# Two-layer transformer forward pass with delta-net, attention, convolution and feed-forward blocks

A Trainium2 kernel in raw Bass, and a series of changes to it. Each change is traced through the code, then its result is given.

Python generators emit closures into one queue per engine, and `play` calls them only after everything has been emitted. Each weight matmul accumulates the products of the rounded part and of the remainder of an activation in the two halves of a PSUM bank, and `raw_sum` adds the halves into SBUF. Tokens of the form (engine, count) become semaphore waits, while rings such as `tv`, `te` and `mbank` hand out buffers together with the tokens that free them. `Stats` sums squares in `SQ[:, 0, :]`, reduces them over the partitions with a matmul against `ones`, and turns the result into a reciprocal root in `RS`. Generators queued with `later` are stepped between matmuls by `flush`, or on demand by `force` when `need` or `get` has to wait.

## The inputs

The reference program's inputs, by name, type and shape:

~~~text
x: float32 [1, 256, 2048]
c: float32 [1, 2048]
positions: int32 [1, 256]
w_ada: float32 [1, 2048, 12288]
b_ada: float32 [1, 12288]
norm_mix: float32 [1, 2048]
norm_ffn: float32 [1, 2048]
w_in: float32 [1, 2048, 9296]
q_a_norm: float32 [1, 512]
kv_a_norm: float32 [1, 512]
w_uq: float32 [1, 512, 1536]
w_ukv: float32 [1, 512, 2048]
w_o_mla: float32 [1, 1024, 2048]
conv_w: float32 [1, 4, 3072]
A_log: float32 [1, 8]
dt_bias: float32 [1, 8]
gdn_norm: float32 [1, 128]
w_o_gdn: float32 [1, 1024, 2048]
w_o: float32 [1, 2048, 2048]
w_gate_up: float32 [1, 2048, 11264]
w_down: float32 [1, 5632, 2048]
final_norm: float32 [2048]
w_in_2: float32 [1, 2048, 5120]
w_dw_2: float32 [1, 31, 1024]
b_dw_2: float32 [1, 1024]
conv_ln_g_2: float32 [1, 1024]
conv_ln_b_2: float32 [1, 1024]
rpb_2: float32 [1, 16, 15, 31]
w_out_2: float32 [1, 2048, 2048]
w_up_2: float32 [1, 2048, 8192]
w_down_2: float32 [1, 8192, 2048]
pre_mix_g_2: float32 [1, 2048]
post_mix_g_2: float32 [1, 2048]
pre_mlp_g_2: float32 [1, 2048]
post_mlp_g_2: float32 [1, 2048]
~~~

## The kernel

This version passes the check below. Parts that the changes do not touch are left out, as marked.

~~~python
import numpy as np
import concourse.bass as bass
from concourse import mybir
from contextlib import ExitStack
T = 256
NRAW, NHL = 5, 3
LAG, EVLAG = 3, 4
AHEAD0, EVLAG0 = 2, 4
N_TILES = 6864
N_ADA = 192
WOUT_ORDER = [8, 9, 10, 11, 12, 13, 14, 0, 1, 2, 3, 4, 5, 6, 7, 15]
ADA_START = 30
ADA_ORDER = (2, 0, 3, 1, 4, 5, 6, 7, 8, 9, 10, 11)
HALF_BLOCKS = 22
EARLY, PAIRS = 8, 0
X_AT, ADALN_AT = 2, 13
COLS = {}
_n = 0
for _name, _w in (("c", 16), ("b_ada", 96), ("norm_mix", 16), ("norm_ffn", 16), ("q_a_norm", 4), ("kv_a_norm", 4),
                  ("conv_w", 96), ("gdn_norm", 1), ("final_norm", 16), ("pre_mix", 16), ("post_mix", 16),
                  ("pre_mlp", 16), ("post_mlp", 16), ("w_dw", 248), ("b_dw", 8), ("ln_g", 8), ("ln_b", 8),
                  ("A_log", 8), ("dt_bias", 8)):
    COLS[_name] = (_n, _w)
    _n += _w
NCOLS = _n
CONSTS = {}
# ... lines 27 to 31 left out
NCONST = _n
def const_array():
    a = np.zeros((128, NCONST), np.float32)
    def put(name, v):
        o, w = CONSTS[name]
        a[:, o:o + w] = v
# ... lines 38 to 59 left out
def program(nc, xT, pos, cols_d, consts_d, wada, wst, bias_d, out, log):
# ... lines 61 to 63 left out
    ALU = mybir.AluOpType
    ACT = mybir.ActivationFunctionType
    AX = mybir.AxisListType.X
    add, sub, mult = ALU.add, ALU.subtract, ALU.mult
    ctx = ExitStack()
    with ctx:
        def sb(name, shape, dt=f32):
            return ctx.enter_context(nc.sbuf_tensor(name, shape, dt))
        RAW = sb("RAW", [128, NRAW, 1024])
        HI = sb("HI", [128, NHL, 1024], f32r)
        LO = sb("LO", [128, NHL, 1024], f32r)
        H1 = sb("H1", [128, 16, 512], f32r)
        H2 = sb("H2", [128, 16, 512], f32r)
        CO = sb("CO", [128, NCOLS])
        CN = sb("CN", [128, NCONST])
        MOD = sb("MOD", [128, 96])
        SC = sb("SC", [128, 256])
        TV = sb("TV", [128, 4, 256])
        TE = sb("TE", [128, 3, 256])
        RS = sb("RS", [128, 3, 256])
        SQ = sb("SQ", [128, 2, 256])
        ADA = sb("ADA", [128, 1024])
        X = sb("X", [128, 16, 256])
# ... lines 87 to 89 left out
        BANK = [ctx.enter_context(nc.psum_tensor(f"BK{i}", [128, 512], f32)) for i in range(8)]
        def sem(name):
            return ctx.enter_context(nc.semaphore(name))
        ENG = ("pe", "act", "dve", "pool", "sp")
# ... lines 94 to 109 left out
        def V(fn, *waits):
            return put("dve", fn, waits)
        def A(fn, *waits):
            return put("act", fn, waits)
        def G(fn, *waits):
            return put("pool", fn, waits)
        def P(fn, *waits):
            return put("pe", fn, waits)
        def D(name, value, fn, *waits):
            flat = []
            for w in waits:
                flat += w if isinstance(w, list) else [w] if w is not None else []
            queue["sp"].append((fn, flat, name))
            return (name, value)
        def now():
            return [(e, count[e]) for e in ("pe", "act", "dve", "pool")]
        def col(name, j=0, w=1):
            return CO[:, COLS[name][0] + j:COLS[name][0] + j + w]
        def cn(name, a=0, b=None):
            o, w = CONSTS[name]
            return CN[:, o + a:o + (w if b is None else b)]
# ... lines 131 to 135 left out
            def get(self):
                while not self.idle:
                    force()
                i = self.idle.pop(0)
                return i, self.items[i], self.free[i]
            def release(self, i, *toks):
                self.free[i] = list(toks)
                assert i not in self.idle
                self.idle.append(i)
# ... lines 145 to 222 left out
        def hi_part(u):
            s = lin_at[u]
            slot = s % NRAW
            hi_tok[u] = A(lambda e: e.activation(HI[:, u % NHL, :], RAW[:, slot, :], ACT.Copy), (f"r{slot}", 16 * (s // NRAW + 1)), unit_pe.get(u - NHL))
# ... lines 227 to 236 left out
        busy = []
        def later(gen, lag=0):
            pending.append([st["tile"] + lag, gen])
        def take(p):
# ... lines 241 to 247 left out
        def flush():
            for p in list(pending):
                if p[0] <= st["tile"] and p in pending and p not in busy:
                    take(p)
# ... lines 252 to 257 left out
        def need(lst, i):
            while lst[i] is None:
                force()
            return lst[i]
        def stagger(gens, width=3):
            active = []
            gens = list(gens)
            while gens or active:
                if gens and len(active) < width:
                    active.append(gens.pop(0))
                for g in list(active):
                    try:
                        next(g)
                    except StopIteration:
                        active.remove(g)
                yield
        def blocks(H, toks, k0, wname, kbase, outs, order=None):
            K = len(toks)
# ... lines 276 to 280 left out
            for c, k in enumerate(order or range(K)):
                for g, (n, evac) in enumerate(outs):
# ... lines 283 to 295 left out
                    if c == K - 1:
                        later(evac(bk, tok, own), st["evlag"])
                    if q == 7:
                        unit_pe[u] = tok
# ... lines 300 to 306 left out
        def block(H, toks, k0, wname, kbase, n, evac):
            return blocks(H, toks, k0, wname, kbase, [(n, evac)])
        def raw_sum(dst, bk, tok, own, *waits, scale=None, part=None):
            i, t, fr = te.get()
            a = A(lambda e: e.activation(t, bk[:, 256:512], ACT.Copy, scale=1.0 if scale is None else scale), tok, fr)
            yield
# ... lines 313 to 317 left out
            else:
                v = V(lambda e: e.scalar_tensor_tensor(dst, bk[:, 0:256], scale, t, mult, add), a, *waits)
            te.release(i, v)
            own[0].release(own[1], v)
            return v
        def split(dst, j, src, tok, *waits, bias=None, scale=None):
            hi, lo = dst[:, j, 0:256], dst[:, j, 256:512]
            if bias is not None:
                a = A(lambda e: e.activation(hi, src, ACT.Identity, bias=bias), tok, *waits)
            else:
                a = A(lambda e: e.activation(hi, src, ACT.Copy, scale=1.0 if scale is None else scale), tok, *waits)
            yield
            if bias is not None:
                return V(lambda e: e.scalar_tensor_tensor(lo, src, bias, hi.bitcast(f32), add, sub), a)
            if scale is not None:
                return V(lambda e: e.scalar_tensor_tensor(lo, src, scale, hi.bitcast(f32), mult, sub), a)
            return V(lambda e: e.tensor_tensor(lo, src, hi.bitcast(f32), sub), a)
        def run_pending():
            while pending:
                force()
        def run(gen):
            for _ in gen:
                pass
        def rsqrt_steps(y, t, src, scale, eps, *waits):
            k = V(lambda e: e.tensor_scalar(t, src, scale, eps, mult, add), *waits)
            yield
            a = A(lambda e: e.activation(y, t, ACT.Ln), k)
            a = A(lambda e: e.activation(y, y, ACT.Exp, scale=-0.5), a)
            yield
            k = V(lambda e: e.tensor_tensor(t, t, y, mult), a)
            k = V(lambda e: e.tensor_tensor(t, t, y, mult), k)
            k = V(lambda e: e.tensor_scalar(t, t, -0.5, 1.5, mult, add), k)
            return V(lambda e: e.tensor_tensor(y, y, t, mult), k)
        def whole(gen):
            while True:
                try:
                    next(gen)
                except StopIteration as end:
                    return end.value
        def rsqrt(*a):
            return whole(rsqrt_steps(*a))
        class Stats:
            def __init__(self, *waits):
                self.last = list(waits)
                self.first = True
                self.done = None
                self.tail = None
                self.n = 0
            def square(self, src, tok, final=False):
                if final:
                    self.tail = A(lambda e: e.activation(SQ[:, 1, :], src, ACT.Square), tok, self.last)
                    self.last = self.last + [self.tail]
                    return self.tail
                if self.first:
                    k = A(lambda e: e.activation(SQ[:, 0, :], src, ACT.Square), tok, self.last)
                    self.first = False
                    self.read = [self.last, self.last]
                else:
                    p = self.n % 2
                    self.n += 1
                    k = A(lambda e: e.activation(B3[:, 6 + p, :], src, ACT.Square), tok, self.read[p])
                    k = G(lambda e: e.tensor_tensor(SQ[:, 0, :], SQ[:, 0, :], B3[:, 6 + p, :], add), k, self.last)
                    self.read[p] = [k]
                self.last = [k]
                return k
            def finish_steps(self, n, eps, *waits, y=None):
                bi, bk, fr = mbank.get()
                def mm(e):
                    r = e.matmul(bk[:, 0:256], cn("ones"), SQ[:, 0, :], start=True, stop=self.tail is None)
                    if self.tail is not None:
                        r = e.matmul(bk[:, 0:256], cn("ones"), SQ[:, 1, :], start=False, stop=True)
                    return r
                m = P(mm, self.last, fr)
                self.done = m
                yield
                v = yield from rsqrt_steps(RS[:, 0, :] if y is None else y, RS[:, 1, :], bk[:, 0:256], 1.0 / n, eps, m, *waits)
                mbank.release(bi, v)
                return v
            def finish(self, *a, **k):
                return whole(self.finish_steps(*a, **k))
        for _ in range(NRAW):
            load_next()
        tk_consts = D("consts", 16, lambda e: e.dma_start(CN[:, :], consts_d))
        PI = B3[:, 1, :].bitcast(i32)
# ... lines 402 to 409 left out
        tk_pos = D("pos", 16, lambda e: e.dma_start(PI, pos.rearrange("(a n) -> a n", a=1).broadcast_to([128, 256])))
        S1 = Stats(tk_x)
        for j in range(16):
            S1.square(X[:, j, :], None)
        for s in range(X_AT, 28):
            proc_next()
        fin = S1.finish_steps(2048, 1e-6)
        next(fin)
        proc_next()
        next(fin)
        proc_next()
        proc_next()
        rs_tok = whole(fin)
        proc_next()
        COS, SIN = B3[:, 2, :], B3[:, 3, :]
        F = B3[:, 4, :]
        Q = B3[:, 5, :]
        rot_tok = [None]
        def rotary():
            k = V(lambda e: e.tensor_copy(F, PI), tk_pos, tk_consts)
            k = V(lambda e: e.tensor_scalar(F, F, cn("invf"), None, mult), k)
            k = V(lambda e: e.tensor_scalar(Q, F, float(1.0 / (2 * np.pi)), 12582912.0, mult, add), k)
            k = V(lambda e: e.tensor_scalar(Q, Q, 12582912.0, None, sub), k)
# ... lines 433 to 442 left out
            PIF = 3.1415925
# ... lines 444 to 449 left out
            rot_tok[0] = A(lambda e: e.activation(COS, Q, ACT.Sin), k, a1)
        def adaln(shift, scale, normname, S_tok, xtoks, out, js, *waits):
            a, b = js[0], js[-1] + 1
            m = [need(mod_tok, 2 * c + j // 8) for c in (shift, scale) for j in (a, b - 1)]
            g = V(lambda e: e.scalar_tensor_tensor(SC[:, 32 + a:32 + b], MOD[:, 16 * scale + a:16 * scale + b], 1.0, col(normname, a, b - a), add, mult),
                  m, tk_cols, *waits)
            def one(j):
                i, t, fr = tv.get()
                k = V(lambda e: e.scalar_tensor_tensor(t, X[:, j, :], SC[:, 32 + j:33 + j], RS[:, 0, :], mult, mult),
                      g, S_tok, xtoks[j], fr)
                yield
                out[j] = yield from split(H1, j, t, k, *waits, bias=MOD[:, 16 * shift + j:16 * shift + j + 1])
                tv.release(i, out[j])
            yield from stagger(one(j) for j in js)
        h_tok = [None] * 16
        for n, _ in enumerate(adaln(0, 1, "norm_mix", rs_tok, [tk_x] * 16, h_tok, range(8))):
            if n < EARLY:
                proc_next()
        HALF = [(j, B2[:, j, :]) for j in range(8)] + [(8, B2[:, 8, :]), (41, B2[:, 9, :])]
# ... lines 469 to 472 left out
        def ev_half(n, dst):
            def f(bk, tok, own):
                half_tok[n] = yield from raw_sum(dst, bk, tok, own)
            return f
# ... lines 477 to 487 left out
        def half_of(n):
            return dict(HALF)[n], need(half_tok, n)
        x_read = now()
        CQ = [X[:, i, :] for i in range(8)]
        KPE = B3[:, 0, :]
        RN = {"kpe": None}
        def rope(dst, src, tok, *waits):
            yield
            bi, bk, fr = mbank.get()
            m = P(lambda e: e.matmul(bk[:, 0:256], cn("rot"), src, start=True, stop=True), tok, fr)
            i, t, fr2 = tv.get()
            v2 = V(lambda e: e.tensor_tensor(dst, src, COS, mult), m, *waits)
            yield
            v1 = V(lambda e: e.tensor_tensor(t, bk[:, 0:256], SIN, mult), m, tk_cos, fr2)
# ... lines 502 to 506 left out
        SQS = [Stats(S1.done), None]
        def ev_c(j):
            def f(bk, tok, bi):
                cq_tok[j] = yield from raw_sum(CQ[j], bk, tok, bi, x_read, part=half_of(j))
                if j == 4:
                    while SQS[0].done is None:
                        force()
                    SQS[1] = Stats(*SQS[0].last, SQS[0].done)
                SQS[j // 4].square(CQ[j], cq_tok[j])
                if j % 4 == 3:
                    yield
                    yield from cnorm(j // 4)
# ... lines 519 to 529 left out
        def ev_kpe(bk, tok, bi):
            k = yield from raw_sum(KPE, bk, tok, bi, part=half_of(8))
            RN["kpe"] = yield from rope(KPE, KPE, k)
# ... lines 533 to 535 left out
            def f(bk, tok, bi):
                dst = B1[:, j, :]
                i, t, fr = tv.get()
                k = yield from raw_sum(t, bk, tok, bi, fr, part=half_of(9 + j) if j % 8 < 4 else None)
                yield
                o = COLS["conv_w"][0] + 4 * j
                v = V(lambda e: e.tensor_scalar(dst, t, CO[:, o + 3:o + 4], None, mult), k, cw_tok)
                for s in (1, 2, 3):
                    v = V(lambda e, s=s: e.scalar_tensor_tensor(dst[:, s:256], t[:, 0:256 - s], CO[:, o + 3 - s:o + 4 - s], dst[:, s:256], mult, add), v)
                s1 = A(lambda e: e.activation(t, dst, ACT.Tanh), v)
                yield
                v = V(lambda e: e.scalar_tensor_tensor(dst, t, 1.0, dst, add, mult), s1)
                tv.release(i, v)
                qkv_tok[j] = v
            return f
        BA = B3[:, 4, :]
        def ev_ba(bk, tok, bi):
            lin_tok["ba"] = yield from raw_sum(BA, bk, tok, bi, tk_cos, part=half_of(41))
# ... lines 554 to 559 left out
        GS = B3[:, 5, :]
        def gs(o, w=16):
            return GS[:, o:o + w]
        BA_T, BETA, SPX, SPE, GG, GC, GL, BG, DK = (gs(0, 32), gs(32), gs(48), gs(64), gs(80), gs(96), gs(112), gs(128), gs(144))
        EA = GS[:, 160:168]
        def m28(x):
            return x.rearrange("p (m h) -> p m h", m=2)
# ... lines 567 to 588 left out
            def cums(e):
                e.matmul(bk2[:, 0:16], cn("tri"), GG, start=True, stop=True)
                return e.matmul(bk2[:, 16:32], cn("ch"), GG, start=True, stop=True)
# ... lines 592 to 642 left out
        SCALE = 192.0 ** -0.5
# ... lines 644 to 650 left out
        SM = SC[:, 64:256]
        av = {}
        mo_tok = [None] * 8
        HD = {}
# ... lines 655 to 689 left out
            def s3(i):
                ti, t, a = mst[i]
                ptr.release(ti, pv(i, t, a))
            return [s0, s1, s2, s2b, s3]
        def pipe_step(stages, step, n):
            for s in range(len(stages) - 1, -1, -1):
                i = step - s
                if 0 <= i < n:
                    stages[s](i)
        def token_major(dst, src, k, *waits):
            mi, mk, mf = mbank.get()
            def tr(e):
                for m in range(2):
                    r = e.transpose(mk[:, 128 * m:128 * m + 128], src[:, 128 * m:128 * m + 128], cn("ident"))
                return r
# ... lines 705 to 711 left out
            def f(bk, tok, bi):
                i, t, fr = ring.get()
                k = yield from raw_sum(t, bk, tok, bi, fr)
                HD[key] = (i, t, k)
# ... lines 716 to 718 left out
            def f(bk, tok, bi):
                i, t, fr = qp_r.get()
                k = yield from raw_sum(t, bk, tok, bi, fr)
                need(RN, "kpe")
                k = yield from rope(t, t, k)
                HD[key] = (i, t, k)
# ... lines 725 to 727 left out
            def f(bk, tok, bi):
                i, t, fr = tv.get()
                k = yield from raw_sum(t, bk, tok, bi, fr)
                yield
                vi, vt, vf = vt_r.get()
                m, a = yield from token_major(vt, t, k, vf)
                tv.release(i, m)
                HD[key] = (vi, vt, a)
# ... lines 736 to 741 left out
            def mm(e):
                e.matmul(bk[:, 0:nk], qn[:, 128 * qb:128 * qb + 128], kn[:, 0:nk], start=True, stop=False)
                return e.matmul(bk[:, 0:nk], qp[o:o + 64, 128 * qb:128 * qb + 128], KPE[o:o + 64, 0:nk], start=False, stop=True)
# ... lines 745 to 751 left out
        def mla_mask(i, p, ps, m, pf):
            qb = i % 2
            return V(lambda e: e.scalar_tensor_tensor(p, ps, SCALE, cn("mm", 128 - 128 * qb, 256), mult, add), m, pf)
# ... lines 755 to 768 left out
                def out():
                    mo_tok[h] = yield from split(H2, 8 + h, bk[:, 0:256], m)
                    mbank.release(bi, mo_tok[h])
# ... lines 772 to 803 left out
        def pair(t, i):
            return t[:, i:i + 2, :].rearrange("p a t -> p (a t)")
        KBG, KDEC, VB, AT, LT, CT, MM_, MT = (pair(X, 2 * i) for i in range(8))
        SS, DD, EG, QG, UU = pair(B2, 16), pair(B2, 18), pair(B2, 20), pair(B2, 22), pair(B3, 6)
        cq_read = [H2_tok[7], tk_cos]
        def h4(x):
            return x.rearrange("p (h n) -> p h n", h=4)
        def h2(x, s):
            return x[:, 256 * s:256 * s + 256]
        def mask4(name, a=0, b=128, n=4):
            return cn(name, a, b).unsqueeze(1).broadcast_to([128, n, 128])
        def colb(x, hg, m):
            return x[:, 8 * m + 4 * hg:8 * m + 4 * hg + 4].unsqueeze(2).broadcast_to([128, 4, 128])
# ... lines 817 to 823 left out
        def hx(t, h):
            return t[:, 128 * h:128 * h + 128]
        FULL = (0, 1, 2, 3)
        SUB = ((0, 1), (2, 3))
# ... lines 828 to 832 left out
        for hg in range(2):
# ... lines 834 to 840 left out
            for mt in range(2):
# ... lines 842 to 861 left out
                def m2h(x):
                    return x.rearrange("p (h n) -> p h n", h=2)
# ... lines 864 to 875 left out
                R = {}
# ... lines 877 to 890 left out
                def side_q(hg=hg, tt=tt, qk=qk):
                    R["qg"] = V(lambda e: e.tensor_tensor(h4(QG), B1[:, 4 * hg:4 * hg + 4, tt], h4(EG), mult), eg_tok, qk, last["QG"])
# ... lines 893 to 972 left out
        for i in range(4):
            tk_x2 = D("x2", 16 * i + 16, lambda e, i=i: e.dma_start(X[:, 4 * i:4 * i + 4, :], xT[:, 4 * i:4 * i + 4, :]), x_free)
        while fills:
            pump(1)
        Z = [B1[:, 16 + i, :] for i in range(8)]
        YA = [B1[:, 8 + i, :] for i in range(8)] + [B2[:, i, :] for i in range(8)]
        GB = [B2[:, 8 + i, :] for i in range(16)]
        z_tok, ya_tok, gb_tok = [None] * 8, [None] * 16, [None] * 16
        free2 = now()
        def ev_z(j):
            def f(bk, tok, bi):
                k = yield from raw_sum(Z[j], bk, tok, bi, v_read1, scale=0.5)
                yield
                i, t, fr = te.get()
                a = A(lambda e: e.activation(t, Z[j], ACT.Tanh), k, fr)
                yield
                z_tok[j] = V(lambda e: e.scalar_tensor_tensor(Z[j], t, 1.0, Z[j], add, mult), a)
                te.release(i, z_tok[j])
            return f
        def ev_gate(dst, toks, j):
            def f(bk, tok, bi):
                k = yield from raw_sum(dst[j], bk, tok, bi, free2, scale=0.5)
                yield
                toks[j] = A(lambda e: e.activation(dst[j], dst[j], ACT.Tanh), k)
            return f
        def ev_ya(j):
            def f(bk, tok, bi):
                i, t, fr = tv.get()
                k = yield from raw_sum(t, bk, tok, bi, fr)
                yield
                ya_tok[j] = V(lambda e: e.scalar_tensor_tensor(YA[j], YA[j], 1.0, t, add, mult), k, need(ga_tok, j))
                tv.release(i, ya_tok[j])
            return f
        ga_tok = [None] * 16
        def fill_b():
            for j in range(8):
                yield from block(H1, h_tok, 0, "w_in", 0, 33 + j, ev_z(j))
            for j in range(16):
                yield from block(H1, h_tok, 0, "w_in", 0, 42 + j, ev_gate(YA, ga_tok, j))
                yield from block(H2, mo_tok, 8, "w_o_mla", 0, j, ev_ya(j))
            for j in range(16):
                yield from block(H1, h_tok, 0, "w_in", 0, 58 + j, ev_gate(GB, gb_tok, j))
        fills.append(fill_b())
        bi, bk, fr = mbank.get()
        for h in range(8):
            i, t, ft = te.get()
            a = A(lambda e, h=h, t=t: e.activation(t, B1[:, h, :], ACT.Square), o_tok[h], ft)
            m = P(lambda e, h=h, t=t, bk=bk: e.matmul(bk[0:8, 0:256], cn("slide", 7 - h, 15 - h), t, start=(h == 0), stop=(h == 7)), a, fr)
            te.release(i, m)
        r = rsqrt(RS[0:8, 0, :], RS[0:8, 1, :], bk[0:8, 0:256], 1.0 / 128, 1e-6, m, now())
        mbank.release(bi, r)
        pump(8)
        gdn_tok = [None] * 8
        for h in range(8):
            if h % 2 == 0:
                bi, bk, fr = mbank.get()
                m = P(lambda e, h=h, bk=bk: [e.matmul(bk[:, 256 * q:256 * q + 256], CN[0:8, h + q:h + q + 1].broadcast_to([8, 128]), RS[0:8, 0, :],
                                                      start=True, stop=True) for q in range(2)][-1], r, fr)
            def one(h, bi, bk, m):
                o = B1[:, h, :]
                v = V(lambda e: e.scalar_tensor_tensor(o, o, col("gdn_norm"), bk[:, 256 * (h % 2):256 * (h % 2) + 256], mult, mult), m)
                if h % 2:
                    mbank.release(bi, v)
                yield
                v = V(lambda e: e.tensor_tensor(o, o, Z[h], mult), v, need(z_tok, h))
                yield
                gdn_tok[h] = yield from split(H2, h, o, v, free2)
            later(one(h, bi, bk, m))
            pump(2)
        while fills:
            pump(1)
        h1_free = ("pe", count["pe"])
        m_tok = [None] * 16
        def ev_yb(j):
            def f(bk, tok, bi):
                i, t, fr = tv.get()
                k = yield from raw_sum(t, bk, tok, bi, fr)
                yield
                v = V(lambda e: e.scalar_tensor_tensor(t, GB[j], 1.0, t, add, mult), k, need(gb_tok, j))
                v = V(lambda e: e.tensor_tensor(t, t, YA[j], add), v, need(ya_tok, j))
                yield
                m_tok[j] = yield from split(H1, j, t, v, h1_free, scale=0.5)
                tv.release(i, m_tok[j])
            return f
        for j in range(16):
            run(block(H2, gdn_tok, 0, "w_o_gdn", 0, j, ev_yb(j)))
        x_tok = [None] * 16
        S = Stats(SQS[1].done, *x_free)
        def ev_res(gate, S, extra):
            def mk(j):
                def f(bk, tok, bi):
                    i, t, fr = tv.get()
                    k = yield from raw_sum(t, bk, tok, bi, fr)
                    yield
                    x_tok[j] = V(lambda e: e.scalar_tensor_tensor(X[:, j, :], t, MOD[:, 16 * gate + j:16 * gate + j + 1], X[:, j, :], mult, add),
                                 k, extra, need(mod_tok, 2 * gate + j // 8), x_tok[j])
                    tv.release(i, x_tok[j])
                    if S is not None:
                        S.square(X[:, j, :], x_tok[j], final=(j == 15 and gate == 2))
                return f
            return mk
        ev = ev_res(2, S, tk_x2)
        for j in range(16):
            run(block(H1, m_tok, 0, "w_o", 0, j, ev(j)))
        run_pending()
        rs_tok = S.finish(2048, 1e-6)
        Sp = S
        h_tok = [None] * 16
        run(adaln(3, 4, "norm_ffn", rs_tok, x_tok, h_tok, range(16), now()))
        def ffn(cuts, up, first, down_name, ev_down):
            at = 0
            for ci, n in enumerate(cuts):
                f_tok = [None] * n
                s0 = 0
                if ci == 0:
                    s0 = first(f_tok)
                for s in range(s0, n):
                    run(up(at + s, s, f_tok))
                h1_last[0] = ("pe", count["pe"])
                for j in range(16):
                    run(block(H2, f_tok, 0, down_name, at, j, ev_down(ci, j)))
                h2_free[0] = [("pe", count["pe"])]
                at += n
            run_pending()
        h1_last = [None]
        def silu_to(dst, src, tok, *waits):
            i, t, fr = te.get()
            a = A(lambda e: e.activation(t, src, ACT.Sigmoid), tok, fr)
            yield
            v = V(lambda e: e.tensor_tensor(dst, src, t, mult), a, *waits)
            te.release(i, v)
            return v
        G_ = {}
# ... lines 1106 to 1124 left out
        def up1(i, s, f_tok):
            for o in up1_outs(i, s, f_tok):
                yield from blocks(H1, h_tok, 0, "w_gate_up", 0, [o])
        def first1(f_tok):
            run(blocks(H1, h_tok, 0, "w_gate_up", 0, up1_outs(0, 0, f_tok) + up1_outs(1, 1, f_tok)))
            return 2
        h2_free = [now()]
        S = Stats(Sp.done)
        R12, R1, ACC2 = B3[:, 0, :], B3[:, 1, :], B3[:, 2, :]
        FP = SC[:, 48:64]
        fp_tok = V(lambda e: e.tensor_tensor(FP, col("final_norm", 0, 16), col("pre_mix", 0, 16), mult), tk_cols)
        u_tok2 = [None] * 16
        acc2 = [None]
        def evd(ci, j):
            f = ev_res(5, S if ci == 2 else None, None)(j)
            def go(bk, tok, bi):
                yield from f(bk, tok, bi)
                if ci < 2:
                    return
                sq = SQ[:, 1, :]
                k = G(lambda e: e.tensor_scalar(sq, X[:, j, :], col("final_norm", j), None, mult), x_tok[j], S.last)
                k = G(lambda e: e.tensor_tensor(ACC2 if j == 0 else sq, sq, sq, mult), k, acc2[0])
                if j:
# ... lines 1148 to 1150 left out
                yield
                u_tok2[j] = yield from split(H1, j, X[:, j, :], x_tok[j], fp_tok, h1_last[0], scale=FP[:, j:j + 1])
            return go
        ffn((15, 15, 14), up1, first1, "w_down", evd)
        ffn_end = now()
        Sp = S
        r_tok = {"r1": None, "r12": None}
        def norms2():
            r1_tok = yield from Sp.finish_steps(2048, 1e-6, ffn_end, y=R1)
            r_tok["r1"] = r1_tok
            bi, bk, fr = mbank.get()
            m = P(lambda e, bk=bk: e.matmul(bk[:, 0:256], cn("ones"), ACC2, start=True, stop=True), acc2[0], fr)
            yield
            v = V(lambda e, bk=bk: e.tensor_tensor(RS[:, 2, :], bk[:, 0:256], R1, mult), m, r1_tok)
            mbank.release(bi, v)
            v = V(lambda e: e.tensor_tensor(RS[:, 2, :], RS[:, 2, :], R1, mult), v)
            v = yield from rsqrt_steps(RS[:, 0, :], RS[:, 1, :], RS[:, 2, :], 1.0 / 2048, 1e-6, v)
            r_tok["r12"] = V(lambda e: e.tensor_tensor(R12, R1, RS[:, 0, :], mult), v)
        later(norms2(), 12)
        b2_free = ffn_end
        UP = B1[:, 0:9, :].rearrange("p a t -> p (a t)")[:, 0:8 * 286].rearrange("p (j n) -> p j n", j=8)
        pad_tok = V(lambda e: e.memset(UP, 0.0), b2_free)
        CA = [B1[:, 9 + j, :] for j in range(8)]
        BB = [B2[:, 13 + i, :] for i in range(4)]
        MEAN = B2[:, 17, :]
# ... lines 1176 to 1183 left out
        HD.clear()
        u_tok, a2_tok = [None] * 8, [None] * 8
        def scaled_sum(dst, bk, tok, bi, *waits):
            k = yield from raw_sum(dst, bk, tok, bi, *waits)
            yield
            return V(lambda e: e.tensor_tensor(dst, dst, R12, mult), k, need(r_tok, "r12"))
        def e_a(j):
            def f(bk, tok, bi):
                a2_tok[j] = yield from scaled_sum(UP[:, j, 15:271], bk, tok, bi, pad_tok)
            return f
        def e_g(j):
            def f(bk, tok, bi):
                i, t, fr = tv.get()
                k = yield from scaled_sum(t, bk, tok, bi, fr)
                yield
                a = A(lambda e: e.activation(t, t, ACT.Tanh, scale=0.5), k)
                yield
                u_tok[j] = V(lambda e: e.scalar_tensor_tensor(UP[:, j, 15:271], t, 1.0, UP[:, j, 15:271], add, mult), a, need(a2_tok, j))
                tv.release(i, u_tok[j])
            return f
        conv_tok = [None] * 8
        cat_tok = [None] * 16
        def conv_gen():
            n = 0
            for j in range(8):
                while u_tok[j] is None:
                    yield
                o = COLS["w_dw"][0] + 31 * j
                k = V(lambda e, j=j, o=o: e.tensor_scalar(CA[j], UP[:, j, 0:256], CO[:, o:o + 1], col("b_dw", j), mult, add), u_tok[j], b2_free, dw_tok)
                for i in range(1, 31):
                    k = V(lambda e, i=i, j=j, o=o: e.scalar_tensor_tensor(CA[j], UP[:, j, i:i + 256], CO[:, o + i:o + i + 1], CA[j], mult, add), k)
                    n += 1
                    if n % CONV_STEP == 0:
                        yield
                conv_tok[j] = k
            bi, bk, fr = mbank.get()
            def sums(e):
                for j in range(8):
                    r = e.matmul(bk[:, 0:256], cn("ones"), CA[j], start=(j == 0), stop=(j == 7))
                return r
            m = P(sums, conv_tok[7], fr)
            k = V(lambda e: e.tensor_scalar(MEAN, bk[:, 0:256], 1.0 / 1024, None, mult), m, b2_free)
            mbank.release(bi, k)
            yield
            for _ in xg:
                yield
            b2, sq_bk, fr = mbank.get()
            for j in range(8):
                conv_tok[j] = V(lambda e, j=j: e.tensor_tensor(CA[j], CA[j], MEAN, sub), k, m)
                yield
                i, t, ft = te.get()
                a = A(lambda e, j=j, t=t: e.activation(t, CA[j], ACT.Square), conv_tok[j], ft)
                yield
                m2 = P(lambda e, j=j, t=t: e.matmul(sq_bk[:, 0:256], cn("ones"), t, start=(j == 0), stop=(j == 7)), a, fr)
                te.release(i, m2)
            yield
            r = yield from rsqrt_steps(RS[:, 0, :], RS[:, 1, :], sq_bk[:, 0:256], 1.0 / 1024, 1e-5, m2, need(r_tok, "r12"))
            mbank.release(b2, r)
            SY.last = [Sp.done, r]
            yield
            def one(j):
                i, t, fr = tv.get()
                v = V(lambda e: e.scalar_tensor_tensor(t, CA[j], col("ln_g", j), RS[:, 0, :], mult, mult), r, fr)
                v = V(lambda e: e.tensor_scalar(t, t, col("ln_b", j), 0.5, add, mult), v)
                yield
                q, y, fy = te.get()
                a = A(lambda e: e.activation(y, t, ACT.Tanh), v, fy)
                yield
                v = V(lambda e: e.scalar_tensor_tensor(t, y, 1.0, t, add, mult), a)
                te.release(q, v)
                yield
                cat_tok[j] = yield from split(H2, j, t, v, b2_free)
                tv.release(i, cat_tok[j])
            for j in range(8):
                later(one(j))
                yield
        SY = Stats()
        CONV_STEP = 3
        cg = conv_gen()
        def xs_gen():
            for j in range(16):
                x_tok[j] = V(lambda e, j=j: e.scalar_tensor_tensor(X[:, j, :], X[:, j, :], col("final_norm", j), R1, mult, mult), need(r_tok, "r1"), u_tok2[j], acc2[0], x_tok[j])
                yield
        xg = xs_gen()
# ... lines 1268 to 1276 left out
        def load_bias(i):
            s = i % 4
            d = D(f"b{s}", 16 * (i // 4 + 1), lambda e: e.dma_start(BB[s], bias_d[i]), b_use[s])
            bm_tok[i] = G(lambda e: e.tensor_tensor(BB[s], BB[s], cn("nm"), add), d)
        def e_r(ring, key):
            HD[key] = None
            def f(bk, tok, bi):
                i, t, fr = ring.get()
                k = yield from scaled_sum(t, bk, tok, bi, fr)
                HD[key] = (i, t, k)
# ... lines 1287 to 1289 left out
            def f(bk, tok, bi):
                i, t, fr = tv.get()
                k = yield from scaled_sum(t, bk, tok, bi, fr)
                yield
                yield
                vi, vt, vf = vt_r.get()
                m, a = yield from token_major(vt, t, k, vf)
                tv.release(i, m)
                HD[key] = (vi, vt, a)
# ... lines 1299 to 1315 left out
        def na_pv(i, t, a):
# ... lines 1317 to 1328 left out
            if i % 4 == 3:
                vt_r.release(vi, m)
                j = 8 + h // 2
                def out():
                    cat_tok[j] = yield from split(H2, j, bk[:, 0:256], m, b2_free)
                    mbank.release(bi, cat_tok[j])
                later(out())
            return m
        def make2(j):
            for b, ev in ((16, e_r(qn_r, ("q", j))), (24, e_r(kn_r, ("k", j))), (32, e_v(("v", j)))):
                yield from block(H1, u_tok2, 0, "w_in2", 0, b + j, ev)
# ... lines 1340 to 1345 left out
        for j in range(1, 8):
            gen = make2(j)
            for _ in range(6):
                next(gen, None)
                next(cg, None)
                if step < 4 * j:
                    pipe_step(stages, step, 32)
                    step += 1
            run(gen)
        def drain():
            for s in range(step, 36):
                pipe_step(stages, s, 32)
                yield
        later(drain())
        later(cg)
        Y = [B2[:, i, :] for i in range(16)]
        y_free = []
        y_tok = [None] * 16
        S = SY
        def ev_y(ci, j, last):
            def f(bk, tok, bi):
                if ci == 0:
                    if not y_free:
                        y_free.extend(now())
                    y_tok[j] = yield from raw_sum(Y[j], bk, tok, bi, y_free)
                else:
                    i, t, fr = tv.get()
                    k = yield from raw_sum(t, bk, tok, bi, fr)
                    yield
                    y_tok[j] = V(lambda e: e.tensor_tensor(Y[j], Y[j], t, add), k, y_tok[j])
                    tv.release(i, y_tok[j])
                if last:
                    S.square(Y[j], y_tok[j], final=(j == 15))
            return f
        run(blocks(H2, cat_tok, 0, "w_out2", 0, [(j, ev_y(0, j, True)) for j in range(5)], WOUT_ORDER))
        for j in range(5, 16):
            run(block(H2, cat_tok, 0, "w_out2", 0, j, ev_y(0, j, True)))
        run_pending()
        rs_tok = S.finish(2048, 1e-6, now())
        Sp = S
        def post(name, rs_tok, then):
            def one(j):
                k = V(lambda e: e.scalar_tensor_tensor(Y[j], Y[j], col(name, j), RS[:, 0, :], mult, mult), rs_tok)
                yield
                x_tok[j] = V(lambda e: e.tensor_tensor(X[:, j, :], X[:, j, :], Y[j], add), k, x_tok[j])
                yield from then(j)
            return stagger(one(j) for j in range(16))
        SX = Stats(Sp.done)
        h1_free = ("pe", count["pe"])
        h_tok = [None] * 16
        def to_mlp(j):
            SX.square(X[:, j, :], x_tok[j])
            yield
            h_tok[j] = yield from split(H1, j, X[:, j, :], x_tok[j], h1_free, scale=col("pre_mlp", j))
        run(post("post_mix", rs_tok, to_mlp))
        r_tok["rx"] = None
        def norm_x():
            need(h_tok, 15)
            r_tok["rx"] = yield from SX.finish_steps(2048, 1e-6, x_tok[15])
            S.last = [SX.done]
        later(norm_x(), 56)
        y_free = []
        h2_free = [now()]
        S = Stats()
        def up2_outs(i, s, f_tok):
            def e1(bk, tok, bi):
                q, t, fr = tv.get()
                k = yield from raw_sum(t, bk, tok, bi, fr)
                yield
                v = V(lambda e: e.scalar_tensor_tensor(t, t, 0.0, RS[:, 0, :], ALU.max, mult), k, need(r_tok, "rx"))
                v = V(lambda e: e.tensor_tensor(t, t, t, mult), v)
                yield
                f_tok[s] = yield from split(H2, s, t, v, h2_free[0])
                tv.release(q, f_tok[s])
            return [(i, e1)]
        def up2(i, s, f_tok):
            yield from blocks(H1, h_tok, 0, "w_up2", 0, up2_outs(i, s, f_tok))
        def first2(f_tok):
            run(blocks(H1, h_tok, 0, "w_up2", 0, [o for i in range(5) for o in up2_outs(i, i, f_tok)]))
            return 5
        def evd2(ci, j):
            return ev_y(ci, j, ci == 3)
        ffn((16, 16, 16, 16), up2, first2, "w_down2", evd2)
        rs_tok = S.finish(2048, 1e-6, now())
        run(post("post_mlp", rs_tok, lambda j: iter(())))
        toks = x_tok
        for i in range(4):
            tk = D("out", 16 * i + 16, lambda e, i=i: e.dma_start(out[:, 4 * i:4 * i + 4, :], X[:, 4 * i:4 * i + 4, :]), toks[4 * i + 3])
        assert st["tile"] == N_TILES, st
        assert st["proc"] == len(kinds) and not pending
        block_ = ctx.enter_context(nc.Block())
        def play(name, e):
            seen = {}
            for fn, waits, inc in queue[name]:
                need = {}
                for s, v in waits:
                    need[s] = max(need.get(s, 0), v)
                for s, v in need.items():
                    if seen.get(s, 0) < v:
                        e.wait_ge(sems[s], v)
# ... lines 1446 to 1452 left out
        def _(e):
            play("sp", e)
            e.wait_ge(sems["out"], 64)
        @block_.scalar
        def _(e):
            play("act", e)
        @block_.vector
        def _(e):
            play("dve", e)
        @block_.gpsimd
        def _(e):
            play("pool", e)
        @block_.tensor
        def _(e):
            play("pe", e)
def kernel(**inp):
# ... lines 1469 to 1471 left out
    I = {k: np.asarray(v) for k, v in inp.items()}
    def feat(v):
        return v.reshape(-1, 128).T
# ... lines 1475 to 1478 left out
    W = {"w_in": np.concatenate([w_in[:, 0:1024], kpe, kpe, w_in[:, 1088:5184], ba, pad, w_in[:, 5200:9296]], axis=1)}
# ... lines 1480 to 1487 left out
    def put(name, v):
        o, w = COLS[name]
        cols[:, o:o + w] = v
    put("c", feat(I["c"][0]))
    put("b_ada", feat(I["b_ada"][0]))
    put("norm_mix", feat(I["norm_mix"][0]))
    put("norm_ffn", feat(I["norm_ffn"][0]))
    put("q_a_norm", feat(I["q_a_norm"][0]))
    put("kv_a_norm", feat(I["kv_a_norm"][0]))
# ... lines 1497 to 1499 left out
    put("pre_mix", feat(I["pre_mix_g_2"][0]))
    put("post_mix", feat(I["post_mix_g_2"][0]))
    put("pre_mlp", feat(I["pre_mlp_g_2"][0]))
    put("post_mlp", feat(I["post_mlp_g_2"][0]))
    put("w_dw", I["w_dw_2"][0].reshape(31, 8, 128).transpose(2, 1, 0).reshape(128, 248))
    put("b_dw", feat(I["b_dw_2"][0]))
# ... lines 1506 to 1520 left out
    aps = {n: nc.dram_tensor(n + "_dram", a.shape, mb.dt.from_np(a.dtype), kind="ExternalInput").ap() for n, a in arrays.items()}
    wst = nc.dram_tensor("wst_dram", (N_TILES // 8, 128, 1024), mb.dt.float32, kind="ExternalInput").ap()
    out = nc.dram_tensor("out_dram", (128, 16, 256), mb.dt.float32, kind="ExternalOutput").ap()
# ... lines 1524 to 1534 left out
~~~

## The check

Each version is built for the chip and then run in the instruction-level simulator with its race detector on. The run must end, and the outputs must be finite and agree with the reference within bounds. A version can fail by a data race (a PSUM bank conflict among them), a semaphore race, a deadlock, NaN or inf, wrong values, a read of memory that it has not written, or a refusal by the build. The simulator fills memory that was never written with NaN and refuses most reads of bytes that still belong to an earlier tile.

## Change 1, to the kernel above

This one passes the check and is taken as given; a later change starts from it.

~~~diff
--- before.py
+++ after.py
@@ -1224,22 +1224,18 @@
             m = P(sums, conv_tok[7], fr)
             k = V(lambda e: e.tensor_scalar(MEAN, bk[:, 0:256], 1.0 / 1024, None, mult), m, b2_free)
             mbank.release(bi, k)
+            S = Stats(Sp.done)
             yield
             for _ in xg:
                 yield
-            b2, sq_bk, fr = mbank.get()
             for j in range(8):
                 conv_tok[j] = V(lambda e, j=j: e.tensor_tensor(CA[j], CA[j], MEAN, sub), k, m)
-                yield
-                i, t, ft = te.get()
-                a = A(lambda e, j=j, t=t: e.activation(t, CA[j], ACT.Square), conv_tok[j], ft)
-                yield
-                m2 = P(lambda e, j=j, t=t: e.matmul(sq_bk[:, 0:256], cn("ones"), t, start=(j == 0), stop=(j == 7)), a, fr)
-                te.release(i, m2)
-            yield
-            r = yield from rsqrt_steps(RS[:, 0, :], RS[:, 1, :], sq_bk[:, 0:256], 1.0 / 1024, 1e-5, m2, need(r_tok, "r12"))
-            mbank.release(b2, r)
-            SY.last = [Sp.done, r]
+                S.square(CA[j], conv_tok[j])
+                yield
+            for _ in range(4):
+                yield
+            r = yield from S.finish_steps(1024, 1e-5, need(r_tok, "r12"))
+            SY.last = [S.done]
             yield
             def one(j):
                 i, t, fr = tv.get()
~~~

## Change 2, on top of change 1

~~~diff
--- before.py
+++ after.py
@@ -362,22 +362,17 @@
                 self.first = True
                 self.done = None
                 self.tail = None
-                self.n = 0
             def square(self, src, tok, final=False):
                 if final:
                     self.tail = A(lambda e: e.activation(SQ[:, 1, :], src, ACT.Square), tok, self.last)
                     self.last = self.last + [self.tail]
                     return self.tail
                 if self.first:
-                    k = A(lambda e: e.activation(SQ[:, 0, :], src, ACT.Square), tok, self.last)
+                    k = G(lambda e: e.tensor_tensor(SQ[:, 0, :], src, src, mult), tok, self.last)
                     self.first = False
-                    self.read = [self.last, self.last]
                 else:
-                    p = self.n % 2
-                    self.n += 1
-                    k = A(lambda e: e.activation(B3[:, 6 + p, :], src, ACT.Square), tok, self.read[p])
-                    k = G(lambda e: e.tensor_tensor(SQ[:, 0, :], SQ[:, 0, :], B3[:, 6 + p, :], add), k, self.last)
-                    self.read[p] = [k]
+                    k = G(lambda e: e.tensor_tensor(SQ[:, 1, :], src, src, mult), tok, self.last)
+                    k = G(lambda e: e.tensor_tensor(SQ[:, 0, :], SQ[:, 0, :], SQ[:, 1, :], add), k)
                 self.last = [k]
                 return k
             def finish_steps(self, n, eps, *waits, y=None):
@@ -1057,7 +1052,7 @@
         for j in range(16):
             run(block(H2, gdn_tok, 0, "w_o_gdn", 0, j, ev_yb(j)))
         x_tok = [None] * 16
-        S = Stats(SQS[1].done, *x_free)
+        S = Stats(SQS[1].done)
         def ev_res(gate, S, extra):
             def mk(j):
                 def f(bk, tok, bi):
@@ -1078,7 +1073,7 @@
         rs_tok = S.finish(2048, 1e-6)
         Sp = S
         h_tok = [None] * 16
-        run(adaln(3, 4, "norm_ffn", rs_tok, x_tok, h_tok, range(16), now()))
+        later(adaln(3, 4, "norm_ffn", rs_tok, x_tok, h_tok, range(16), now()))
         def ffn(cuts, up, first, down_name, ev_down):
             at = 0
             for ci, n in enumerate(cuts):
@@ -1386,19 +1381,20 @@
                 x_tok[j] = V(lambda e: e.tensor_tensor(X[:, j, :], X[:, j, :], Y[j], add), k, x_tok[j])
                 yield from then(j)
             return stagger(one(j) for j in range(16))
-        SX = Stats(Sp.done)
+        S = Stats(Sp.done)
         h1_free = ("pe", count["pe"])
         h_tok = [None] * 16
         def to_mlp(j):
-            SX.square(X[:, j, :], x_tok[j])
+            S.square(X[:, j, :], x_tok[j])
             yield
             h_tok[j] = yield from split(H1, j, X[:, j, :], x_tok[j], h1_free, scale=col("pre_mlp", j))
-        run(post("post_mix", rs_tok, to_mlp))
+        later(post("post_mix", rs_tok, to_mlp))
+        Sp = S
         r_tok["rx"] = None
         def norm_x():
             need(h_tok, 15)
-            r_tok["rx"] = yield from SX.finish_steps(2048, 1e-6, x_tok[15])
-            S.last = [SX.done]
+            r_tok["rx"] = yield from Sp.finish_steps(2048, 1e-6, x_tok[15])
+            S.last = [Sp.done]
         later(norm_x(), 56)
         y_free = []
         h2_free = [now()]
~~~

`Stats.square` moves to Pool with `SQ[:, 1, :]` as scratch, `x_free` is dropped, and `adaln` and `post("post_mix", ...)` are queued with `later`, with `S` replacing `SX`. Two things are to be checked: whether `SQ[:, 1, :]` is never overwritten before its last reader, `evd` included, and whether `S` inside `to_mlp` names, when it executes, the `Stats` that `norm_x` finishes.

In `square`, Pool writes `SQ[:, 1, :]`, a Pool add waiting on `k` reads it, and the next write waits on that add through `self.last`. In `evd`, `tensor_scalar` into `sq` waits on `S.last`, the multiply that reads it waits on `k`, and the last Pool instruction is added to `S.last`. The ACT tail waits on `self.last`. This place holds.

`later` only appends, and `post` returns a `stagger` that has not started. The text then runs on through `Sp = S`, `later(norm_x(), 56)` and `S = Stats()`. The `S` in `to_mlp` is the variable of `program`, so at its first step it names that last object, whose `last` is empty. `to_mlp(0)` has Pool write `SQ[:, 0, :]` after `x_tok[0]` alone.

`norm_x` finishes `Sp`, which received no square: `self.last` is still `SY`'s matmul and `tail` is None. Its single matmul reads `SQ[:, 0, :]`. `x_tok[0]` follows `SY`'s matmul through `rs_tok`, but nothing orders the Pool write against this second read. The sum would also lack its squares; the race is met before outputs are compared.

Verdict: it fails with a data race.

Result: the version failed with a data race.

~~~text
RaceCondition: Single-core race (core 0)
WRITE(SQ) without proper synchronization with prior op READ(SQ) which is PE instruction #10548, but this WRITE is only synchronized with PE instructions through #10547.
Prior Instruction I-25831 :  PE Matmult wait:S[s_pe]>=5248 out=[dt.float32@BK7_set:[[512, 128], [1, 256]]] in=[dt.float32@SQ_set:[[512, 128], [1, 256]], dt.float32@CN_set+128:[[1936, 128], [1, 128]]] start_tensor_calc=True stop_tensor_calc=True tile_size=(128, 128) tile_position=(0, 0)  update:S[s_pe]++1
Current Instruction I-14210 :  PL TensorTensor wait:S[s_dve]>=2588 out=[dt.float32@SQ_set:[[512, 128], [1, 256]]] in=[dt.float32@X_set:[[4096, 128], [1, 256]], dt.float32@X_set:[[4096, 128], [1, 256]]] op=AluOpType.mult  update:S[s_pool]++1
~~~

## Change 3, to the kernel above

~~~diff
--- before.py
+++ after.py
@@ -1078,7 +1078,7 @@
         rs_tok = S.finish(2048, 1e-6)
         Sp = S
         h_tok = [None] * 16
-        run(adaln(3, 4, "norm_ffn", rs_tok, x_tok, h_tok, range(16), now()))
+        later(adaln(3, 4, "norm_ffn", rs_tok, x_tok, h_tok, range(16), now()))
         def ffn(cuts, up, first, down_name, ev_down):
             at = 0
             for ci, n in enumerate(cuts):
@@ -1227,18 +1227,18 @@
             yield
             for _ in xg:
                 yield
-            b2, sq_bk, fr = mbank.get()
+            bi, bk, fr = mbank.get()
             for j in range(8):
                 conv_tok[j] = V(lambda e, j=j: e.tensor_tensor(CA[j], CA[j], MEAN, sub), k, m)
                 yield
                 i, t, ft = te.get()
                 a = A(lambda e, j=j, t=t: e.activation(t, CA[j], ACT.Square), conv_tok[j], ft)
                 yield
-                m2 = P(lambda e, j=j, t=t: e.matmul(sq_bk[:, 0:256], cn("ones"), t, start=(j == 0), stop=(j == 7)), a, fr)
+                m2 = P(lambda e, j=j, t=t, bk=bk: e.matmul(bk[:, 0:256], cn("ones"), t, start=(j == 0), stop=(j == 7)), a, fr)
                 te.release(i, m2)
             yield
-            r = yield from rsqrt_steps(RS[:, 0, :], RS[:, 1, :], sq_bk[:, 0:256], 1.0 / 1024, 1e-5, m2, need(r_tok, "r12"))
-            mbank.release(b2, r)
+            r = yield from rsqrt_steps(RS[:, 0, :], RS[:, 1, :], bk[:, 0:256], 1.0 / 1024, 1e-5, m2, need(r_tok, "r12"))
+            mbank.release(bi, r)
             SY.last = [Sp.done, r]
             yield
             def one(j):
@@ -1397,7 +1397,7 @@
             SX.square(X[:, j, :], x_tok[j])
             yield
             h_tok[j] = yield from split(H1, j, X[:, j, :], x_tok[j], h1_free, scale=col("pre_mlp", j))
-        run(post("post_mix", rs_tok, to_mlp))
+        later(post("post_mix", rs_tok, to_mlp))
         r_tok["rx"] = None
         def norm_x():
             need(h_tok, 15)
~~~

The second `adaln` and `post("post_mix", ...)` are queued with `later`, and `conv_gen` reuses the names `bi` and `bk` for its variance bank. Two things are to be checked: whether `sums` and the `MEAN` lambda, called in `play`, still address the bank whose `fr` they waited on, and whether the deferred generators emit their reads of `RS[:, 0, :]` before its next writer.

`sums` and the `MEAN` lambda read `bk` as a free variable of `conv_gen`, and `play` calls both after all emission. By then the second `bi, bk, fr = mbank.get()` has rebound `bk`, so both address the variance bank. Their waits were fixed at emission: `m = P(sums, conv_tok[7], fr)` holds the `fr` of the first bank.

`release` appends a bank to the end of `idle` and `get` pops the front, and between the two lie the yields over `xg`, during which other generators use banks. The second bank's own `fr`, which names the reader of its earlier tenant, is given only to the `m2` matmuls, later in the PE queue. The first matmul of `sums`, reading `CA[0]`, therefore writes that bank with no wait on the read that evacuates the earlier tenant. The Trainium skill's PSUM page says two engines in one bank and quadrant collide, reads included.

The `RS[:, 0, :]` reads are in order: `ffn` ends with `run_pending()` before `norms2` is queued, and `norm_x` first takes `need(h_tok, 15)`. The bank conflict decides.

Verdict: it fails with a data race.

Result: the version failed with a data race.

~~~text
PsumBankConflict: PSUM bank conflict (core 0): PE WRITE(BK6) and the earlier Activation READ(BK6) both use PSUM bank 6, partitions 0-31, and nothing orders them: the earlier instruction is Activation instruction #1485 and engine PE is only synchronized with Activation instructions through #1484. Two engines may not access one 2048-byte PSUM bank within the same 32-partition quadrant at the same time, reads included and whether or not their bytes overlap (here partitions 0-127 on Activation and 0-127 on PE): the bank is one single-ported RAM per partition and the hardware does not arbitrate. On trn2 the NEFF runs to completion and NRT reports TRAINIUM_NC_ERROR_TYPE_PSUM_COLLISION (NRT_EXEC_COMPLETED_WITH_ERR, code 1004), a colliding read can return corrupted data and a colliding Activation or DVE write is mostly dropped; measured for every pairing of a PE write, an Activation read or write and a DVE read or write in one block, clean across quadrants and across banks. Order the two with a semaphore wait, or put them on different banks. (neuron-cc's scheduler fences such pairs, in a pass concourse does not run; Tile serializes the accesses to each PSUM bank.)
[cut]
~~~

## Change 4, to the kernel above

~~~diff
--- before.py
+++ after.py
@@ -369,15 +369,11 @@
                     self.last = self.last + [self.tail]
                     return self.tail
                 if self.first:
-                    k = A(lambda e: e.activation(SQ[:, 0, :], src, ACT.Square), tok, self.last)
+                    k = G(lambda e: e.tensor_tensor(SQ[:, 0, :], src, src, mult), tok, self.last)
                     self.first = False
-                    self.read = [self.last, self.last]
                 else:
-                    p = self.n % 2
-                    self.n += 1
-                    k = A(lambda e: e.activation(B3[:, 6 + p, :], src, ACT.Square), tok, self.read[p])
-                    k = G(lambda e: e.tensor_tensor(SQ[:, 0, :], SQ[:, 0, :], B3[:, 6 + p, :], add), k, self.last)
-                    self.read[p] = [k]
+                    k = G(lambda e: e.tensor_tensor(SQ[:, 1, :], src, src, mult), tok, self.last)
+                    k = G(lambda e: e.tensor_tensor(SQ[:, 0, :], SQ[:, 0, :], SQ[:, 1, :], add), k)
                 self.last = [k]
                 return k
             def finish_steps(self, n, eps, *waits, y=None):
@@ -1057,7 +1053,7 @@
         for j in range(16):
             run(block(H2, gdn_tok, 0, "w_o_gdn", 0, j, ev_yb(j)))
         x_tok = [None] * 16
-        S = Stats(SQS[1].done, *x_free)
+        S = Stats(SQS[1].done)
         def ev_res(gate, S, extra):
             def mk(j):
                 def f(bk, tok, bi):
~~~

`Stats.square` now squares and accumulates on Pool with `SQ[:, 1, :]` as scratch instead of `B3[:, 6 + p, :]`, and `x_free` leaves the residual `Stats`. Two things are to be checked: whether `SQ[:, 1, :]`, shared with `evd` and the `final` tail, is rewritten only after its last reader, and whether the residual `S` needs no ordering beyond `SQS[1].done` and each `x_tok[j]`.

An object's first scratch write of `SQ[:, 1, :]` waits on its multiply into `SQ[:, 0, :]`, and each later one waits through `self.last` on the Pool add that read the scratch before. In `evd`, `tensor_scalar` into `sq` waits on `S.last`, and the multiply that reads it waits on `k`. No yield parts the square from these, and `evd` adds its last Pool instruction to `S.last`, on which the next scratch write waits. The ACT tail for `j == 15` waits on `self.last`, so on the last add. The second matmul reads the tail, it is `S.done`, and the next object is `Stats(Sp.done)`.

The squares of the residual `S` now touch only `SQ` and read `X[:, j, :]`; the `B3` rows that `UU` views are no longer written by them. `SQS[1].done` is the matmul after `SQS[1]`'s last add. Each square also waits on `x_tok[j]`, a DVE instruction waiting on `tk_x2`, whose value 64 needs all four loads of 16, each issued after `x_free`. That order is still present, and every `src` lies in SBUF, which Pool can read.

Verdict: it passes the check.

Result: the version passed the check.

## Change 5, to the kernel above

~~~diff
--- before.py
+++ after.py
@@ -1057,7 +1057,7 @@
         for j in range(16):
             run(block(H2, gdn_tok, 0, "w_o_gdn", 0, j, ev_yb(j)))
         x_tok = [None] * 16
-        S = Stats(SQS[1].done, *x_free)
+        S = Stats(SQS[1].done)
         def ev_res(gate, S, extra):
             def mk(j):
                 def f(bk, tok, bi):
@@ -1068,7 +1068,7 @@
                                  k, extra, need(mod_tok, 2 * gate + j // 8), x_tok[j])
                     tv.release(i, x_tok[j])
                     if S is not None:
-                        S.square(X[:, j, :], x_tok[j], final=(j == 15 and gate == 2))
+                        S.square(X[:, j, :], x_tok[j])
                 return f
             return mk
         ev = ev_res(2, S, tk_x2)
@@ -1198,7 +1198,8 @@
                 yield
                 a = A(lambda e: e.activation(t, t, ACT.Tanh, scale=0.5), k)
                 yield
-                u_tok[j] = V(lambda e: e.scalar_tensor_tensor(UP[:, j, 15:271], t, 1.0, UP[:, j, 15:271], add, mult), a, need(a2_tok, j))
+                v = V(lambda e: e.scalar_tensor_tensor(UP[:, j, 15:271], t, 1.0, UP[:, j, 15:271], add, mult), a, need(a2_tok, j))
+                u_tok[j] = V(lambda e: e.tensor_scalar(UP[:, j, 15:271], UP[:, j, 15:271], 0.5, None, mult), v)
                 tv.release(i, u_tok[j])
             return f
         conv_tok = [None] * 8
~~~

The residual `Stats` drops `x_free` and its `final` square, and `e_g` multiplies `UP[:, j, 15:271]` by 0.5 before setting `u_tok[j]`. Two things are to be checked: whether each write to `B3[:, 6 + p, :]` still follows `x_free`, through `tk_x2` and `x_tok[j]`, and whether the gate's factor 0.5 reaches `CA[j]` exactly once, counting what `dw_tok` stands for.

Every write to `B3[:, 6 + p, :]` waits on `tok`, here `x_tok[j]`. That DVE instruction waits on `extra`, which is `tk_x2` with value 64: four loads of 16, each issued after `x_free`. The order survives. Without `final`, the sixteenth square takes the ordinary Pool add, `tail` stays None, and one matmul reads the same sum.

In `e_g`, `t` becomes tanh(g/2), and `scalar_tensor_tensor` leaves (t + 1)·a, which is 2·a·sigmoid(g). `conv_gen` computes `CA[j]` as taps times `UP` plus `col("b_dw", j)`, with no printed half, and the kernel passes; the half must be applied in the lines left out, and `dw_tok`, on which the first `tensor_scalar` waits, points to the taps. `cw_tok` shows the same scheme: `ACT.Tanh` of `dst` and then (t + 1)·`dst` is silu of 2·`dst`, which needs halved taps.

The added `tensor_scalar(..., 0.5, None, mult)` applies the half again, so `CA[j]` holds conv/2 + `b_dw`. Layer norm cancels a common scale, but the bias and the `1e-5` are not scaled. The normalized values behind `cat_tok[j]` are wrong.

Verdict: it gives wrong values.

Result: the version gave wrong values.

~~~text
output 0 (1, 256, 2048): relative error 5.407e-02 (under 2e-2 is asked for); farthest at (0, 5, 47): -1.5027062892913818 for -1.0213901996612549
~~~

## Change 6, to the kernel above

~~~diff
--- before.py
+++ after.py
@@ -1389,22 +1389,22 @@
                 yield
                 x_tok[j] = V(lambda e: e.tensor_tensor(X[:, j, :], X[:, j, :], Y[j], add), k, x_tok[j])
                 yield from then(j)
-            return stagger(one(j) for j in range(16))
-        SX = Stats(Sp.done)
+            run(stagger(one(j) for j in range(16)))
+        S = Stats(Sp.done)
         h1_free = ("pe", count["pe"])
         h_tok = [None] * 16
         def to_mlp(j):
-            SX.square(X[:, j, :], x_tok[j])
+            S.square(X[:, j, :], x_tok[j])
             yield
             h_tok[j] = yield from split(H1, j, X[:, j, :], x_tok[j], h1_free, scale=col("pre_mlp", j))
-        run(post("post_mix", rs_tok, to_mlp))
+        post("post_mix", rs_tok, to_mlp)
+        Sp = S
         r_tok["rx"] = None
         def norm_x():
-            need(h_tok, 15)
-            r_tok["rx"] = yield from SX.finish_steps(2048, 1e-6, x_tok[15])
-            S.last = [SX.done]
+            r_tok["rx"] = yield from Sp.finish_steps(2048, 1e-6, x_tok[15])
+            S.last = [Sp.done]
         later(norm_x(), 56)
-        y_free = []
+        y_free = now()
         h2_free = [now()]
         S = Stats()
         def up2_outs(i, s, f_tok):
@@ -1427,7 +1427,7 @@
             return ev_y(ci, j, ci == 3)
         ffn((16, 16, 16, 16), up2, first2, "w_down2", evd2)
         rs_tok = S.finish(2048, 1e-6, now())
-        run(post("post_mlp", rs_tok, lambda j: iter(())))
+        post("post_mlp", rs_tok, lambda j: iter(()))
         toks = x_tok
         for i in range(4):
             tk = D("out", 16 * i + 16, lambda e, i=i: e.dma_start(out[:, 4 * i:4 * i + 4, :], X[:, 4 * i:4 * i + 4, :]), toks[4 * i + 3])
~~~

`post` now runs its own `stagger`, `S` and `Sp` replace `SX`, `norm_x` loses its `need(h_tok, 15)`, and `y_free` is taken by `now()` before the second feed-forward. Two things are to be checked: whether `to_mlp` and `norm_x` square into and finish the same `Stats` despite the rebinding of `S`, and whether that `now()` covers every earlier access of `Y`.

`post` now calls `run(stagger(...))` in its body, so `post("post_mix", rs_tok, to_mlp)` performs all sixteen `to_mlp` calls before it returns. During them `S` is the object just made by `S = Stats(Sp.done)`. `Sp = S` then keeps it, and the later `S = Stats()` rebinds only `S`. `norm_x` looks up `Sp` when it is stepped, and no later statement in the printed sequence assigns `Sp`, so it finishes the object holding the sixteen squares. Its `S.last = [Sp.done]` goes to the new `S`. All `h_tok` entries were set inside `post`, so the removed `need` had nothing left to force.

`now()` returns the counts of PE, ACT, DVE and Pool. Before it, `run_pending()` emptied the queue, `S.finish` ran whole, and `post` emitted its multiply into `Y[j]` and its add reading `Y[j]` for all sixteen `j`. Only `norm_x` is pending, and its `finish_steps` uses `SQ`, `RS` and a bank, not `Y`. In `ev_y` the list is not empty, so `raw_sum` into `Y[j]` waits on counts that cover every earlier access.

Verdict: it passes the check.

Result: the version passed the check.
